# A change to a kernel

A Trainium2 kernel in raw Bass. Each change is traced through the code before it is run; then its result is given, and at the end why.

## The inputs

From the reference program:

~~~python
D_MODEL = 2048
BATCH = 1
SEQ = 256
DEPTH = 2
DEC_BATCH = 8
DEC_SEQ = 8
PAST_LEN = 2048
PAGE_SIZE = 128
EXPAND = 2
E_WIDTH = EXPAND * D_MODEL
N_A = DEPTH // 2
N_B = DEPTH - N_A
DK_A = 128
H_A = D_MODEL // DK_A
DV_A = E_WIDTH // H_A
HD_B = 64
H_B = E_WIDTH // HD_B
KV_B = H_B // 8
G_B = H_B // KV_B
WINDOW = 128
N_META = 16
CHUNK = 16
EPS = 1e-6
NEG_BIG = -1e30
TINY = 1e-30
kernel_name = 'yoco_hgrn2_swa_sink_alibi_step'
_drawn_inputs = setup_inputs
def setup_inputs(seed: int = 0) -> dict:
    key = jax.random.key(seed)
    ks = jax.random.split(key, 20)
    f32 = jnp.float32
    wb = min(WINDOW, PAST_LEN)
    za = 2 * H_A * DK_A + 2 * E_WIDTH
    def nrm(k, shape, s):
        return s * jax.random.normal(k, shape, f32)
    return {
        'x_prompt': nrm(ks[0], (BATCH, SEQ, D_MODEL), 1.0),
        'x_sample': nrm(ks[1], (DEC_BATCH, DEC_SEQ, D_MODEL), 1.0),
        'state_hgrn': nrm(ks[2], (N_A, DEC_BATCH, H_A, DK_A, DV_A), 0.3),
        'cache_k': nrm(ks[3], (DEC_BATCH, wb, KV_B, HD_B), 1.0),
        'cache_v': nrm(ks[4], (DEC_BATCH, wb, KV_B, HD_B), 1.0),
        'meta_tokens': nrm(ks[5], (N_META, D_MODEL), 1.0),
        'norm_a': 1.0 + nrm(ks[6], (N_A, D_MODEL), 0.02),
        'w_in_a': nrm(ks[7], (N_A, D_MODEL, za), D_MODEL ** -0.5),
        'lb_a': nrm(ks[8], (N_A, H_A * DK_A), 0.5),
        'onorm_a': 1.0 + nrm(ks[9], (N_A, DV_A), 0.02),
        'w_out_a': nrm(ks[10], (N_A, E_WIDTH, D_MODEL), E_WIDTH ** -0.5),
        'norm_kv': 1.0 + nrm(ks[11], (D_MODEL,), 0.02),
        'w_kv': nrm(ks[12], (D_MODEL, 2 * KV_B * HD_B), D_MODEL ** -0.5),
        'norm_b': 1.0 + nrm(ks[13], (N_B, D_MODEL), 0.02),
        'w_in_b': nrm(ks[14], (N_B, D_MODEL, 2 * E_WIDTH), D_MODEL ** -0.5),
        'sink_b': nrm(ks[15], (N_B, H_B), 0.5),
        'w_out_b': nrm(ks[16], (N_B, E_WIDTH, D_MODEL), E_WIDTH ** -0.5),
        'norm_f': 1.0 + nrm(ks[17], (D_MODEL,), 0.02),
    }
def setup_inputs(seed=0):
    import zlib
    import numpy as np
    out = dict(_drawn_inputs(seed))
    spreads = {}
    factors = {'state_hgrn': 3.06,
     'onorm_a': 5.207,
     'norm_kv': 2.914,
     'norm_b': 8.0,
     'sink_b': 26.523,
     'norm_f': 7.96}
    for name, (base, spread) in spreads.items():
        noise = np.random.default_rng([zlib.crc32(name.encode()), seed]).standard_normal(out[name].shape)
        drawn = base * np.exp(spread * noise) if base else spread * noise
        out[name] = __import__('jax').numpy.asarray(drawn.astype(out[name].dtype))
    for name, factor in factors.items():
        out[name] = (out[name] * factor).astype(out[name].dtype)
    return out
~~~

## The kernel

This version passes the check below. Parts that the changes do not touch are left out, as marked.

~~~python
import numpy as np
import concourse.bass as bass
from concourse import mybir
from contextlib import ExitStack
F32 = mybir.dt.float32
F32R = mybir.dt.float32r
ACT = mybir.ActivationFunctionType
ALU = mybir.AluOpType
AX = mybir.AxisListType
P = 128
D = 2048
META, SEQ, NB, TS = 16, 256, 8, 8
TP = META + SEQ
T = TP + NB * TS
TQ = T - META
KT = D // P
H = 16
DV = 256
ET = 2 * KT
KV, G, HD = 8, 8, 64
WIN = 128
EPS = 1e-6
BIG = 1e30
SLAB = 4
SLAB_W = SLAB * 256
RING = 4
SLABS_H = 3 * KT // SLAB
SLABS_OUT = ET // SLAB
SLABS_KV = 4 * KT // SLAB
SLABS_G = 4 * KT // SLAB
BASE_OUT_A = H * SLABS_H
BASE_KV = BASE_OUT_A + (D // 256) * SLABS_OUT
BASE_B = BASE_KV + SLABS_KV
BASE_OUT_B = BASE_B + KV * SLABS_G
N_SLABS = BASE_OUT_B + (D // 256) * SLABS_OUT
TAIL = T - 2 * P
TAILP = TP - 2 * P
LEVELS = 7
LV_TOKENS = [T, T, T, TP, 2 * P, 2 * P, 2 * P]
TOT_LEN = [T, T // 2, T // 4, T // 8, TP // 16, 2 * P // 32, 2 * P // 64, 2]
TOT_AT = [0] + [sum(TOT_LEN[1:l]) for l in range(1, LEVELS + 1)]
TOT_N = sum(TOT_LEN[1:])
QS_W = TAIL + TS
UNITS = G + 2
SCORES = 5
NKEYS = META + P
SC = NKEYS + 2 * P
SS = WIN + NB * TS
C_MASK = 0
C_MASK3 = C_MASK + (LEVELS + 1) * P
C_ROWS = C_MASK3 + 5 * TAIL
C_IDENT = C_ROWS + NB + 1
C_ONES = C_IDENT + P
C_ALL1 = C_ONES + P
C_DIST = 0
C_DIST_S = C_DIST + SC
C_SLOPE = C_DIST_S + 2 * SS
C_SLOPE_S = C_SLOPE + G
C_ALL2 = C_SLOPE_S + 2
UNUSED = 2 * KT * T - (2 * T + KV * T + C_ALL2 + KV * (G + 2) + 16 * P + NB * WIN + T + 4 * TQ + 4 * NB * TS + G + 2)
def tables():
    t1 = np.zeros((P, C_ALL1), np.float32)
    s, t = np.arange(P)[:, None], np.arange(P)[None, :]
    for n, l in enumerate([6, 5, 4, 3, 2, 1, 0]):
        t1[:, C_MASK + n * P:C_MASK + (n + 1) * P] = ((s ^ t) >> l == 1) & (t > s)
    t1[:, C_MASK + LEVELS * P:C_MASK + (LEVELS + 1) * P] = s == t
# ... lines 67 to 78 left out
    for at, q0, k0, n in ((C_DIST, META, 0, NKEYS), (C_DIST + NKEYS, META + P, META, 2 * P)):
# ... lines 80 to 83 left out
    for half in range(2):
        at = C_DIST_S + half * SS
# ... lines 86 to 96 left out
def trunk(nc, x_in, w_in, s0_in, cv_in, ckd_in, vec_in, sink_in, t1_in, t2_in, ckold_in, cvold_in,
          y_out, st_prompt, st_sample, k_out, v_out, ckold_out, cvold_out):
    stack = ExitStack()
    def sb(name, shape, dt=F32, scope=None):
        return (scope or stack).enter_context(nc.sbuf_tensor(name, shape, dt))
    def sem(name):
        return stack.enter_context(nc.semaphore(name))
    with stack:
        raw = sb("raw", [P, RING, SLAB, 256])
        split = sb("split", [P, RING, 2, SLAB, 256], F32R)
        t1 = sb("t1", [P, C_ALL1])
        vec = sb("vec", [P, 4 * KT + 2])
        rstd = sb("rstd", [P, T])
        xT = sb("xT", [P, KT, T])
        ogin = sb("ogin", [P, 4, 2, T])
        sqo, sqsum = sb("sqo", [P, 2, T]), sb("sqsum", [P, 2, T])
        VA, VKV, VB, VF, VO = 0, KT, 2 * KT, 3 * KT, 4 * KT
        ident, ones = t1[:, C_IDENT:C_IDENT + P], t1[:, C_ONES:C_ONES + P]
        s1 = stack.enter_context(ExitStack())
        xnH, xnL = sb("xnH", [P, KT, T], F32R, s1), sb("xnL", [P, KT, T], F32R, s1)
        xn = sb("xn", [P, 2, T], F32, s1)
        qs, fs, ks, sigq = (sb(n, [P, T], F32, s1) for n in ("qs", "fs", "ks", "sigq"))
        qc = [sb(f"qc{l}", [P, T if l < 4 else TP], F32, s1) for l in range(LEVELS + 1)]
        kr = [ks] + [sb(f"kr{l}", [P, T if l < 4 else TP], F32, s1) for l in range(1, LEVELS + 1)]
        tot_all = sb("tot_all", [P, TOT_N], F32, s1)
        tot = [fs] + [tot_all[:, TOT_AT[l]:TOT_AT[l] + TOT_LEN[l]] for l in range(1, LEVELS + 1)]
        kx, kf = sb("kx", [P, P], F32, s1), sb("kf", [P, T], F32, s1)
        iT = sb("iT", [P, 2, T], F32, s1)
        V = sb("V", [P, 3, DV], F32, s1)
# ... lines 126 to 132 left out
        on = sb("on", [P, 3, DV], F32, s1)
# ... lines 134 to 137 left out
        sq_sum4, sq_new = ogin[:, 0:2].rearrange("p a b t -> p (a b) t"), ogin[:, 2:4].rearrange("p a b t -> p (a b) t")
        sq_new4 = [sq_new, S0[:].rearrange("p b e -> p (b e)")[:, 0:4 * T].rearrange("p (a t) -> p a t", a=4)]
        s1.close()
        s2 = stack.enter_context(ExitStack())
        ogH0, ogL0, ogH1, ogL1 = (sb(n, [P, KT, T], F32R, s2) for n in ("ogH0", "ogL0", "ogH1", "ogL1"))
        ogH, ogL = [ogH0, ogH1], [ogL0, ogL1]
        yst = sb("yst", [P, 4, TQ], F32, s2)
        s2.close()
        s3 = stack.enter_context(ExitStack())
        xkH, xkL = sb("xkH", [P, KT, T], F32R, s3), sb("xkL", [P, KT, T], F32R, s3)
        xk = sb("xk", [P, 2, T], F32, s3)
        kT = sb("kT", [P, KV, T], F32, s3)
        t2 = sb("t2", [P, C_ALL2], F32, s3)
        sinks = sb("sinks", [P, KV, G + 2], F32, s3)
        vtok = sb("vtok", [P, 4, 4 * P], F32, s3)
        ckT, kg = sb("ckT", [P, NB, WIN], F32, s3), sb("kg", [P, T], F32, s3)
        qT, qsam = sb("qT", [P, 4, TQ], F32, s3), sb("qsam", [P, NB, 4, TS], F32, s3)
# ... lines 155 to 158 left out
        cv, vg = sb("cv", [P, NB, HD], F32, s3), sb("vg", [P, 4, HD], F32, s3)
        sc, pT = sb("sc", [P, SCORES, SC], F32, s3), sb("pT", [P, 2, 4 * P], F32, s3)
# ... lines 161 to 163 left out
        pz = stack.enter_context(nc.psum_tensor("pz", [P, 4, 512], F32))
        RA0, RA1, RO, RT = (stack.enter_context(nc.psum_tensor(n, [P, 512], F32))
                            for n in ("RA0", "RA1", "RO", "RT"))
        scratch = nc.dram_tensor("og_scratch", [ET, P, T], F32, kind="Internal").ap()
# ... lines 168 to 179 left out
            "lev_done", "masked_ready", "att_ready", "cross_done", "cross_copied", "kfT_done",
            "kt_copied", "kts_ready", "vT_done", "v_copied", "o_done", "ssq_ready", "ms3_ready",
            "rs3_ready", "on_ready", "s0_scaled", "st_done", "sp_copied", "st_added", "g_sig",
            "g_ready", "oT_done", "og_ready", "og_stored", "st_stored", "sp_stored"))
        x_loaded = [sem(f"x_loaded{i}") for i in range(4)]
        og_loaded = [sem(f"og_loaded{i}") for i in range(4)]
        y_stored = [sem(f"y_stored{i}") for i in range(2)]
        (ogh_ready, ogl_ready, x_added, k_copied, k_spread, kv_stored, vtok_done, vtok_copied,
         sinks_ready, staged, ck_loaded, q_copied, qk_done, biased, max_ready, mm_ready, sm_ready,
         exp_ready, den_ready, rden_ready, p_ready, tr_done, pt_copied, pv_done, o_copied,
         g0_copied, gb_sig, gb_ready, ob_ready, slope_ready, y_ready, old_stored, vt_copied,
         obg_stored, qsam_ready, v_staged, ones_loaded, sq_made, sq_added,
         sqo_ready, sqsum_ready) = (sem(n) for n in (
            "ogh_ready", "ogl_ready", "x_added", "k_copied", "k_spread", "kv_stored", "vtok_done",
            "vtok_copied", "sinks_ready", "staged", "ck_loaded", "q_copied", "qk_done", "biased",
            "max_ready", "mm_ready", "sm_ready", "exp_ready", "den_ready", "rden_ready", "p_ready",
            "tr_done", "pt_copied", "pv_done", "o_copied", "g0_copied", "gb_sig", "gb_ready",
            "ob_ready", "slope_ready", "y_ready", "old_stored", "vt_copied", "obg_stored",
            "qsam_ready", "v_staged", "ones_loaded", "sq_made", "sq_added",
            "sqo_ready", "sqsum_ready"))
        def early(x, limit):
            return isinstance(x, int) and x < limit
        def load_slab(sp, g, s):
            if not early(g, RING):
                sp.wait_ge(w_lo, g - RING + 1)
            sp.dma_start(raw[:, s % RING], w_in[bass.ds(g, 1)].rearrange("a p n -> p (a n)")
                         ).then_inc(w_loaded[s % RING], 16)
        def split_hi(act, g, s, turn):
            act.wait_ge(w_loaded[s % RING], 16 * (turn + 1))
            if not early(g, RING):
                act.wait_ge(mm_done, g - RING + 1)
            nc.scalar.activation(split[:, s % RING, 0], raw[:, s % RING], ACT.Copy).then_inc(w_hi, 1)
        def split_lo(dve, g, s):
            dve.wait_ge(w_hi, g + 1)
            nc.vector.tensor_tensor(split[:, s % RING, 1], raw[:, s % RING],
                                    split[:, s % RING, 0].bitcast(F32), ALU.subtract).then_inc(w_lo, 1)
        def products(pe, g, s, kt0, bank, high, low, n, first, last):
            pe.wait_ge(w_lo, g + 1)
# ... lines 218 to 228 left out
        def root_dve(dve, c, n):
            dve.wait_ge(sq_used, c + 1)
            nc.vector.tensor_scalar(rstd[:, 0:n], RA0[:, 0:n], 1.0 / D, EPS, ALU.mult, ALU.add).then_inc(ms_ready, 1)
            dve.wait_ge(root_ready, c + 1)
            nc.vector.reciprocal(rstd[:, 0:n], rstd[:, 0:n]).then_inc(rstd_ready, 1)
            dve.wait_ge(rstd_ready, c + 1)
        def root_act(act, c, n):
            act.wait_ge(ms_ready, c + 1)
            nc.scalar.activation(rstd[:, 0:n], rstd[:, 0:n], ACT.Sqrt).then_inc(root_ready, 1)
        def sums_before(c):
            return 1 + (D // 256 - 1) * (c - 1) if c else 0
        def sum_squares(pe, c, n):
            for buf in (sqsum, sqo) if c else (sqsum,):
                if buf is sqsum:
                    pe.wait_ge(sqsum_ready, sums_before(c + 1))
                else:
                    pe.wait_ge(sq_ready, c)
                for e in range(2):
                    done = nc.tensor.matmul(RA0[:, 0:n], ones, buf[:, e, 0:n], start=buf is sqsum and e == 0,
                                            stop=(buf is sqo or c == 0) and e == 1)
            done.then_inc(sq_used, 1)
        def scaled(dve, ft, slot, done, buf, gcol, c0, n):
            if not early(done, 2):
                dve.wait_ge(xl_ready, done - 1)
            nc.vector.scalar_tensor_tensor(buf[:, slot, 0:n], xT[:, ft, c0:c0 + n], vec[:, gcol + ft:gcol + ft + 1],
                                           rstd[:, c0:c0 + n], ALU.mult, ALU.mult).then_inc(xn_ready, 1)
        def scaled_hi(act, ft, slot, done, buf, high, n):
            act.wait_ge(xn_ready, done + 1)
            nc.scalar.activation(high[:, ft, 0:n], buf[:, slot, 0:n], ACT.Copy).then_inc(xh_ready, 1)
        def scaled_lo(dve, ft, slot, done, buf, high, low, n):
            dve.wait_ge(xh_ready, done + 1)
            nc.vector.tensor_tensor(low[:, ft, 0:n], buf[:, slot, 0:n], high[:, ft, 0:n].bitcast(F32),
                                    ALU.subtract).then_inc(xl_ready, 1)
        def normalise_dve(dve, made, buf, gcol, high, low, c0, n, tiles):
            for ft in tiles:
                scaled(dve, ft, ft % 2, made + ft, buf, gcol, c0, n)
                if ft % 2:
                    scaled_lo(dve, ft - 1, 0, made + ft - 1, buf, high, low, n)
                    scaled_lo(dve, ft, 1, made + ft, buf, high, low, n)
        def normalise_act(act, made, buf, high, n, tiles):
            for ft in tiles:
                scaled_hi(act, ft, ft % 2, made + ft, buf, high, n)
        def pair_source(held, c, n):
            return ogin[:, c % 4, :, 0:n] if c < ET // 2 - len(held) else held[c - ET // 2][:, :, 0:n]
        def pair(x, c, n):
            return x[2 * c // KT][:, 2 * c % KT:2 * c % KT + 2, 0:n]
        block = stack.enter_context(nc.Block())
        @block.sync
        def _(sp):
# ... lines 278 to 344 left out
            def group_round(n):
                for s in range(SLABS_G):
# ... lines 347 to 356 left out
                    if s == 13 and not early(n, 1):
                        sp.wait_ge(ob_ready, n)
                        sp.dma_start(scratch[bass.ds(4 * n - 4, 4), :, 0:TQ].rearrange("a p n -> p a n"), gate[:]
                                     ).then_inc(obg_stored, 16)
            group_round(0)
            with sp.Fori(1, KV) as n:
                group_round(n)
            for s in range(RING):
                load_slab(sp, BASE_OUT_B + s, s)
            sp.wait_ge(obg_stored, 16 * (KV - 1))
            first_out_rounds(BASE_OUT_B, ET // 2, 2, TQ, lambda: None)
            with sp.Fori(2, D // 256) as j:
                for s in range(SLABS_OUT):
                    load_slab(sp, BASE_OUT_B + SLABS_OUT * j + s, s)
            for f in range(0, KT, 2):
                sp.wait_ge(y_ready, f + 2)
                i = f // 2 % 2
                sp.dma_start(y_out[f:f + 2].rearrange("a p n -> p a n"), yst[:, 2 * i:2 * i + 2]).then_inc(y_stored[i], 16)
            for i in range(2):
                sp.wait_ge(y_stored[i], 16 * KT // 4)
            sp.wait_ge(st_stored, 16 * H)
            sp.wait_ge(sp_stored, 16 * H)
            sp.wait_ge(kv_stored, 32)
            sp.wait_ge(obg_stored, 16 * (KV - 1))
            sp.wait_ge(old_stored, 32)
        @block.gpsimd
        def _(pool):
            nc.gpsimd.memset(Qs[:], 0.0)
            nc.gpsimd.memset(attX[:], 0.0)
            for i, value in enumerate((1.0 / DV, EPS, -0.5)):
                nc.gpsimd.memset(norm_const[:, i], value)
            nc.gpsimd.memset(ssq[:], 0.0).then_inc(zeroed, 1)
            pool.dma_start(ckold_out, ckold_in).then_inc(old_stored, 16)
            pool.dma_start(cvold_out, cvold_in).then_inc(old_stored, 16)
            pool.wait_ge(ones_loaded, 16)
            def keep(out, x):
                one = t1[0:x.shape[0], C_ONES:C_ONES + 1]
                for _ in range(len(x.shape) - 2):
                    one = one.unsqueeze(2)
                return nc.gpsimd.tensor_tensor(out, x, one.broadcast_to(list(x.shape)), ALU.mult)
            def tail(h):
                pool.wait_ge(ssq_ready, h + 1)
                nc.gpsimd.tensor_tensor(ms3[:, 0], ssq[:], norm_const[:, 0], ALU.mult).then_inc(ms3_ready, 1)
                pool.wait_ge(ms3_ready, 2 * h + 1)
                nc.gpsimd.tensor_tensor(ms3[:, 1], ms3[:, 0], norm_const[:, 1], ALU.add).then_inc(ms3_ready, 1)
                pool.wait_ge(ms3_ready, 2 * h + 2)
                nc.gpsimd.tensor_tensor(rs3[:], ms3[:, 1], norm_const[:, 2], ALU.pow).then_inc(rs3_ready, 1)
            def head(h):
                for l in range(LEVELS):
                    n, b = LV_TOKENS[l], 1 << l
                    if l == 0:
                        pool.wait_ge(qc0_ready, h + 1)
                    else:
                        pool.wait_ge(lev_mul, LEVELS * h + l)
                        pool.wait_ge(lev_copied, LEVELS * h + l)
                    def halves(x, which):
                        return x[:, 0:n].rearrange("p (b two h) -> p b two h", two=2, h=b)[:, :, which]
                    keep(halves(qc[l + 1], 0), halves(qc[l], 0))
                    nc.gpsimd.tensor_copy(halves(kr[l + 1], 1), halves(kr[l], 1)).then_inc(lev_copied, 1)
                pool.wait_ge(lev_copied, LEVELS * (h + 1))
                keep(kf[:, 2 * P:TP], kr[4][:, 2 * P:TP])
                nc.gpsimd.tensor_copy(kf[:, TP:T], kr[3][:, TP:T]).then_inc(kft_copied, 1)
                pool.wait_ge(kt_copied, h + 1)
                nc.gpsimd.tensor_tensor(kts[0:TAIL], kt[0:TAIL, 2:3].broadcast_to([TAIL, NB + 1, P]),
                                        t1[0:TAIL, C_ROWS:C_ROWS + NB + 1].unsqueeze(2).broadcast_to([TAIL, NB + 1, P]),
                                        ALU.mult).then_inc(kts_ready, 1)
                pool.wait_ge(o_done, 2 * (h + 1))
                nc.gpsimd.tensor_tensor(S0[:], S0[:], tot[3][:, TP // 8:TP // 8 + NB].unsqueeze(2).broadcast_to([P, NB, DV]),
                                        ALU.mult).then_inc(s0_scaled, 1)
                tail(h)
            head(0)
            with pool.Fori(1, H) as h:
                head(h)
            def stage(n):
                if not early(n, 1):
                    pool.wait_ge(qk_done, UNITS * n)
                    pool.wait_ge(sm_ready, UNITS * n)
                keep(kg[:].unsqueeze(1), kT[:, bass.ds(n, 1)])
                nc.gpsimd.tensor_copy(sinkg[:].unsqueeze(1), sinks[:, bass.ds(n, 1)]).then_inc(staged, 1)
                if not early(n, 1):
                    pool.wait_ge(pv_done, UNITS * n)
                keep(vg[:, 1:3], vtok[:, 1:3, bass.ds(n * HD, HD)])
                nc.gpsimd.tensor_copy(vg[0:META, 0:1], vtok[0:META, 0:1, bass.ds(n * HD, HD)])
                nc.gpsimd.tensor_copy(vg[0:NB * TS, 3:4], vtok[0:NB * TS, 3:4, bass.ds(n * HD, HD)]).then_inc(v_staged, 1)
                pool.wait_ge(q_copied, 2 * (n + 1))
                for w in range(4):
                    done = keep(qsam[:, :, w], qT[:, w, SEQ:TQ].rearrange("p (b t) -> p b t", t=TS))
                done.then_inc(qsam_ready, 1)
            pool.wait_ge(k_spread, 64)
            pool.wait_ge(vtok_copied, 4)
            pool.wait_ge(sinks_ready, 1)
            stage(0)
            with pool.Fori(1, KV) as n:
                stage(n)
        @block.scalar
        def _(act):
            act.dma_start(t1[:, C_ROWS:], t1_in[:, C_ROWS:]).then_inc(ones_loaded, 16)
            act.dma_start(vec[:], vec_in).then_inc(vec_loaded, 16)
            for c in range(1, 4):
                act.wait_ge(x_loaded[c], 16)
                if c == 3:
                    act.wait_ge(sq_added, 2)
                nc.scalar.activation(sq_new4[(c - 1) % 2], xT[:, 4 * c:4 * c + 4], ACT.Square).then_inc(sq_made, 1)
            act.dma_start(t1[:, 0:C_ROWS], t1_in[:, 0:C_ROWS]).then_inc(t1_loaded, 16)
            act.wait_ge(sq_added, 4)
            act.dma_start(S0[:].rearrange("p b e -> p (b e)"), s0_in[0]).then_inc(s0_loaded, 16)
            root_act(act, 0, T)
            for s in range(RING):
                split_hi(act, s, s, 0)
                normalise_act(act, 0, xn, xnH, T, range(4 * s, 4 * s + 4))
            def finish_head(h, s):
                t = h - 1
                if s == 1:
                    act.wait_ge(cross_done, t + 1)
                    if not early(h, 2):
                        act.wait_ge(o_done, 2 * t)
                    nc.scalar.activation(att[:, 2], RO[:, 0:P], ACT.Copy)
                    nc.scalar.activation(attX[:, :, 0:TAILP], RO[:, P:P + 2 * TAILP].rearrange("p (a n) -> p a n", a=2),
                                         ACT.Copy).then_inc(cross_copied, 1)
                    act.wait_ge(kfT_done, t + 1)
                    nc.scalar.activation(kt[:, 0:2], RT[:, 0:2 * P].rearrange("p (a n) -> p a n", a=2), ACT.Copy)
                    nc.scalar.activation(kt[0:TAIL, 2], RT[0:TAIL, 2 * P:3 * P], ACT.Copy).then_inc(kt_copied, 1)
                if s == 2:
                    act.wait_ge(vT_done, 2 * (t + 1))
                    nc.scalar.activation(V[:, 0:2], RA0[:].rearrange("p (a n) -> p a n", a=2), ACT.Copy)
                    nc.scalar.activation(V[0:TAIL, 2], RA1[0:TAIL, 0:DV], ACT.Copy).then_inc(v_copied, 1)
                if s == 3:
                    act.wait_ge(mm_done, SLABS_H * h)
# ... lines 485 to 543 left out
            def out_projection(base, before, held, ready, overlaid, finish, n):
                def hooks(s):
                    if s == 3:
                        act.wait_ge(mm_done, base)
                        gather(before, (0, 1), held, ready, n)
                    finish(s)
                    if s == 3:
                        gather(before, (2, 3), held, ready, n)
                    if s == 6:
                        for semaphore, value in overlaid:
                            act.wait_ge(semaphore, value)
                    if 4 <= s < 10:
                        gather(before, (2 * s - 4, 2 * s - 3), held, ready, n)
                out_round(base, 0, hooks)
                out_round(base, 1, hooks)
                with act.Fori(2, D // 256) as j:
                    out_round(base, j)
            out_projection(BASE_OUT_A, 0, [og[:]], (og_ready, H), [(st_done, 5 * H), (s0_scaled, H)],
                           lambda s: finish_head(H, s), T)
            for s in range(RING):
                split_hi(act, BASE_KV + s, s, BASE_KV // RING)
            root_act(act, 1, T)
            normalise_act(act, KT, xk, xkH, T, range(KT))
            for s in range(RING, SLABS_KV):
                split_hi(act, BASE_KV + s, s, BASE_KV // RING + s // RING)
                if s in (7, 11):
                    j = s // 4 - 1
                    act.wait_ge(mm_done, BASE_KV + 4 * j + 4)
                    nc.scalar.activation(ktmp[:, 2 * j:2 * j + 2], pz[:, 2 * j:2 * j + 2, 0:T], ACT.Copy).then_inc(k_copied, 1)
                if s == 15:
                    act.wait_ge(mm_done, BASE_KV + 12)
                    nc.scalar.activation(vT[:, 0:2], pz[:, 0:2, 0:T], ACT.Copy).then_inc(vt_copied, 1)
            for s in range(RING):
                split_hi(act, BASE_B + s, s, BASE_B // RING)
                if s == 3:
                    act.wait_ge(mm_done, BASE_KV + SLABS_KV)
                    nc.scalar.activation(vT[:, 2:4], pz[:, 2:4, 0:T], ACT.Copy).then_inc(vt_copied, 1)
                normalise_act(act, 2 * KT, xk, xkH, TQ, range(4 * s, 4 * s + 4))
            act.wait_ge(vtok_done, 4)
            nc.scalar.activation(vtok[0:META, 0], RA0[0:META, :], ACT.Copy).then_inc(vtok_copied, 1)
            nc.scalar.activation(vtok[:, 1], RA1[:, :], ACT.Copy).then_inc(vtok_copied, 1)
            nc.scalar.activation(vtok[:, 2], RO[:, :], ACT.Copy).then_inc(vtok_copied, 1)
            nc.scalar.activation(vtok[0:NB * TS, 3], RT[0:NB * TS, :], ACT.Copy).then_inc(vtok_copied, 1)
            def exps(n, u):
                k, r = UNITS * n + u, u % SCORES
# ... lines 589 to 593 left out
                for part, i in parts:
                    nc.scalar.activation(part, part, ACT.Exp, bias=stat[:, r, 2, i:i + 1], scale=HD ** -0.5,
                                         accum_out=stat[:, r, 5, i:i + 1])
                nc.scalar.activation(stat[:, r, 4], stat[:, r, 3], ACT.Exp, scale=HD ** -0.5).then_inc(exp_ready, 1)
            def copy_p(n, u):
                k, r = UNITS * n + u, u % 2
# ... lines 600 to 623 left out
            def finish_group(n, s):
                for u in range(UNITS):
                    for at, what in ((15 + u, copy_o), (13 + u, copy_p), (10 + u, exps)):
                        if at == s + SLABS_G:
                            what(n - 1, u)
                if s == 3:
                    act.wait_ge(mm_done, BASE_B + SLABS_G * n)
                    act.wait_ge(g0_copied, n)
                    nc.scalar.activation(sgb[:, 0:2], gate[:, 0:2], ACT.Sigmoid)
                    nc.scalar.activation(sgb[:, 2:4], pz[:, 2:4, 0:TQ], ACT.Sigmoid).then_inc(gb_sig, 1)
            def group_round(n):
                for s in range(SLABS_G):
# ... lines 636 to 643 left out
                    if s in (7, 11):
                        j = s // 4 - 1
                        act.wait_ge(mm_done, BASE_B + SLABS_G * n + 4 * j + 4)
                        nc.scalar.activation(qT[:, 2 * j:2 * j + 2], pz[:, 2 * j:2 * j + 2, 0:TQ], ACT.Copy).then_inc(q_copied, 1)
                    if s == 15:
                        act.wait_ge(mm_done, BASE_B + SLABS_G * n + 12)
                        if not early(n, 1):
                            act.wait_ge(obg_stored, 16 * n)
                        nc.scalar.activation(gate[:, 0:2], pz[:, 0:2, 0:TQ], ACT.Copy).then_inc(g0_copied, 1)
            act.wait_ge(kv_stored, 32)
            group_round(0)
            with act.Fori(1, KV) as n:
                group_round(n)
            out_projection(BASE_OUT_B, ET // 2, [gate[:, 0:2], gate[:, 2:4]], (ob_ready, KV),
                           [(sm_ready, UNITS * KV), (v_staged, KV), (qsam_ready, KV)],
                           lambda s: finish_group(KV, s), TQ)
            root_act(act, 2, TQ)
        @block.vector
        def _(dve):
            quarters = [xT[:, 4 * c:4 * c + 4] for c in range(4)]
            dve.wait_ge(x_loaded[0], 16)
            nc.vector.tensor_tensor(sq_sum4, quarters[0], quarters[0], ALU.mult).then_inc(sq_added, 1)
            for c in range(1, 4):
# ... lines 667 to 669 left out
            dve.wait_ge(sq_added, 4)
            nc.vector.tensor_tensor(sqsum[:], sq_sum4[:, 0:2], sq_sum4[:, 2:4], ALU.add).then_inc(sqsum_ready, 1)
            root_dve(dve, 0, T)
            dve.wait_ge(vec_loaded, 16)
            for s in range(RING):
                split_lo(dve, s, s)
                normalise_dve(dve, 0, xn, VA, xnH, xnL, 0, T, range(4 * s, 4 * s + 4))
            dve.wait_ge(t1_loaded, 16)
            dve.wait_ge(zeroed, 1)
            def doubling(h, l):
                n, b = LV_TOKENS[l], 1 << l
                dve.wait_ge(lev_copied, LEVELS * h + l)
                dve.wait_ge(lev_mul, LEVELS * h + l)
                def halves(x, which):
                    return x[:, 0:n].rearrange("p (b two h) -> p b two h", two=2, h=b)[:, :, which]
                blocks = tot[l][:, 0:n // b].rearrange("p (b two) -> p b two", two=2)
                shape = [P, n // (2 * b), b]
                nc.vector.tensor_tensor(halves(qc[l + 1], 1), halves(qc[l], 1), blocks[:, :, 0:1].broadcast_to(shape), ALU.mult)
                nc.vector.tensor_tensor(halves(kr[l + 1], 0), halves(kr[l], 0), blocks[:, :, 1:2].broadcast_to(shape), ALU.mult)
                nc.vector.tensor_tensor(tot[l + 1][:, 0:n // (2 * b)], blocks[:, :, 0], blocks[:, :, 1], ALU.mult
                                        ).then_inc(lev_mul, 1)
# ... lines 691 to 786 left out
            def add_pair(base, c, j, bank, c0, n):
                at = (D // 256) * (c - 1) + j
                dve.wait_ge(mm_done, base + SLABS_OUT * (j + 1))
                x = xT[:, bass.ds(2 * j, 2), c0:c0 + n]
                nc.vector.tensor_tensor(x, x, pz[:, bank:bank + 2, 0:n], ALU.add).then_inc(x_added, 1)
                dve.wait_ge(x_added, at + 1)
                if early(j, 1):
                    nc.vector.tensor_tensor(sqsum[:, :, 0:n], x, x, ALU.mult).then_inc(sqsum_ready, 1)
                elif isinstance(j, int) and j == D // 256 - 1:
                    nc.vector.tensor_tensor(sqo[:, :, 0:n], x, x, ALU.mult).then_inc(sq_ready, 1)
                    return
                else:
                    nc.vector.tensor_tensor(sqo[:, :, 0:n], x, x, ALU.mult).then_inc(sqo_ready, 1)
                    dve.wait_ge(sqo_ready, (D // 256 - 2) * (c - 1) + j)
                    nc.vector.tensor_tensor(sqsum[:, :, 0:n], sqsum[:, :, 0:n], sqo[:, :, 0:n], ALU.add).then_inc(sqsum_ready, 1)
                dve.wait_ge(sqsum_ready, sums_before(c) + j + 1)
            def out_projection(base, c, held, finish, c0, n):
                def out_round(j, par, hooks=None):
                    for s in range(SLABS_OUT):
                        split_lo(dve, base + SLABS_OUT * j + s, s)
                        if hooks:
                            hooks(SLABS_OUT * j + s)
                        if s == 3 and not early(j, 1):
                            add_pair(base, c, j - 1, 2 * (1 - par), c0, n)
                def hooks(s):
                    before = ET // 2 * (c - 1)
                    if s == 3:
                        gather(before, (0, 1), held, n)
                    finish(s)
                    if s == 3:
                        gather(before, (2, 3), held, n)
                    if 4 <= s < 10:
                        gather(before, (2 * s - 4, 2 * s - 3), held, n)
                out_round(0, 0, hooks)
                out_round(1, 1, hooks)
                with dve.Fori(2, D // 256, 2) as j:
                    out_round(j, 0)
                    out_round(j + 1, 1)
            out_projection(BASE_OUT_A, 1, [og[:]], lambda s: finish_head(H, s), 0, T)
            for s in range(RING):
                split_lo(dve, BASE_KV + s, s)
            add_pair(BASE_OUT_A, 1, D // 256 - 1, 2, 0, T)
            root_dve(dve, 1, T)
            normalise_dve(dve, KT, xk, VKV, xkH, xkL, 0, T, range(KT))
            for s in range(RING, SLABS_KV):
                split_lo(dve, BASE_KV + s, s)
                if s == 15:
                    dve.wait_ge(sink_loaded, 16)
                    dve.wait_ge(t2_loaded, 16)
                    nc.vector.tensor_scalar(sinks[:], sinks[:], HD ** 0.5, None, ALU.mult).then_inc(sinks_ready, 1)
            for s in range(RING):
                split_lo(dve, BASE_B + s, s)
                dve.wait_ge(mm_done, BASE_KV + 13 + s)
                normalise_dve(dve, 2 * KT, xk, VB, xkH, xkL, META, TQ, range(4 * s, 4 * s + 4))
            def scores(n, u):
                k, r = UNITS * n + u, u % SCORES
                bank = RA0 if u % 2 == 0 else RA1
                dve.wait_ge(qk_done, k + 1)
                dve.wait_ge(staged, n + 1)
                if not early(k, SCORES):
# ... lines 847 to 879 left out
            def finish_group(n, s):
                for u in range(UNITS):
                    for at, what in ((11 + u, divide), (9 + u, scores)):
                        if at == s + SLABS_G:
                            what(n - 1, u)
                if s == 4:
                    dve.wait_ge(gb_sig, n)
                    nc.vector.tensor_tensor(gate[:, 0:2], gate[:, 0:2], sgb[:, 0:2], ALU.mult)
                    nc.vector.tensor_tensor(gate[:, 2:4], pz[:, 2:4, 0:TQ], sgb[:, 2:4], ALU.mult).then_inc(gb_ready, 1)
                if s == 8:
                    dve.wait_ge(o_copied, 5 * n)
                    dve.wait_ge(gb_ready, n)
                    nc.vector.tensor_tensor(gate[:], gate[:], ob[:], ALU.mult).then_inc(ob_ready, 1)
            def group_round(n):
                for s in range(SLABS_G):
# ... lines 895 to 902 left out
                    if s == 8 and not early(n, 1):
                        nc.vector.tensor_scalar(t2[:, C_SLOPE:C_ALL2], t2[:, C_SLOPE:C_ALL2], 0.5, None, ALU.mult
                                                ).then_inc(slope_ready, 1)
                        dve.wait_ge(slope_ready, n)
            group_round(0)
            with dve.Fori(1, KV) as n:
                group_round(n)
            out_projection(BASE_OUT_B, 2, [gate[:, 0:2], gate[:, 2:4]], lambda s: finish_group(KV, s), META, TQ)
            add_pair(BASE_OUT_B, 2, D // 256 - 1, 2, META, TQ)
            root_dve(dve, 2, TQ)
            for f in range(KT):
                if f >= 4 and f % 2 == 0:
                    dve.wait_ge(y_stored[f // 2 % 2], 16 * (f // 4))
                nc.vector.scalar_tensor_tensor(yst[:, f % 4], xT[:, f, META:T], vec[:, VF + f:VF + f + 1], rstd[:, 0:TQ],
                                               ALU.mult, ALU.mult).then_inc(y_ready, 1)
        @block.tensor
        def _(pe):
            pe.wait_ge(ones_loaded, 16)
            sum_squares(pe, 0, T)
            def levels(h, i):
                if i == 0:
# ... lines 924 to 1014 left out
            def finish_head(h, s):
                if s in (0, 1):
                    states(h - 1, 2 * s)
                    states(h - 1, 2 * s + 1)
                if s == 2:
                    states(h - 1, 4)
                if s == 3:
                    turn_back(h - 1)
# ... lines 1023 to 1047 left out
            def out_projection(base, c, free, free_next, before_first, finish, n):
                def out_round(j, par):
                    for s in range(SLABS_OUT):
                        if early(j, 1):
                            if s == 0:
                                before_first()
                                pe.wait_ge(*free)
                            pe.wait_ge(ogl_ready, ET // 2 * (c - 1) + 2 * s + 2)
                        if s == 0 and isinstance(j, int) and j == 1:
                            pe.wait_ge(*free_next)
                        if s == 0 and not early(j, 2):
                            pe.wait_ge(x_added, (D // 256) * (c - 1) + j - 1)
                        products(pe, base + SLABS_OUT * j + s, s, SLAB * s, 2 * par, ogH, ogL, n, s == 0, s == SLABS_OUT - 1)
                        if early(j, 1):
                            finish(s)
                out_round(0, 0)
                out_round(1, 1)
                with pe.Fori(2, D // 256, 2) as j:
                    out_round(j, 0)
                    out_round(j + 1, 1)
# ... lines 1068 to 1135 left out
            def value_products(n, u):
# ... lines 1137 to 1151 left out
                    nc.tensor.matmul(RO[half, P:2 * P], vg[:, 2], pT[:, r, 3 * P:4 * P], start=False, stop=True
                                     ).then_inc(pv_done, 1)
                    return
                half = slice(64 * (u - G), 64 * (u - G) + 64)
                for four in range(2):
                    c0, p0 = four * P, four * 2 * P
                    for j in range(4):
                        out, p = RO[half, c0 + 32 * j:c0 + 32 * j + 32], p0 + 32 * j
                        nc.tensor.matmul(out, cv[:, 4 * four + j], pT[:, r, p:p + 32], start=True, stop=False)
                        done = nc.tensor.matmul(out, vg[0:NB * TS, 3], pT[0:NB * TS, r, p + P:p + P + 32],
                                                start=False, stop=True)
                done.then_inc(pv_done, 1)
            def finish_group(n, s):
                for u in range(UNITS):
                    for at, what in ((11 + u, value_products), (9 + u, turn_p), (5 + u, score_products)):
                        if at == s + SLABS_G:
                            what(n - 1, u)
            def group_round(n):
                for s in range(SLABS_G):
                    if s == 0 and not early(n, 1):
                        pe.wait_ge(g0_copied, n)
                    if s == 4 and not early(n, 1):
                        pe.wait_ge(gb_ready, n)
                    if s == 4 and early(n, 1):
                        pe.wait_ge(vt_copied, 2)
                    if s in (8, 12):
                        pe.wait_ge(q_copied, 2 * n + s // 4 - 1)
# ... lines 1179 to 1195 left out
_OUTS = [("y", (KT, P, TQ)), ("st_prompt", (H, P, DV)), ("st_sample", (H, P, NB * DV)), ("k", (4, P, T)),
# ... lines 1197 to 1200 left out
def kernel(x_prompt, x_sample, state_hgrn, cache_k, cache_v, meta_tokens, norm_a, w_in_a, lb_a, onorm_a,
# ... lines 1202 to 1207 left out
    xp, xs, st, ck, cv, meta, na, wa, on, woa, nkv, wkv, nb, wb, sink, wob, nf = arr
# ... lines 1209 to 1225 left out
    vec = np.concatenate([a.reshape(-1, P).T for a in (na[0], nkv, nb[0], nf, on[0])], axis=1)
# ... lines 1227 to 1233 left out
    for name, a in (("x", x_in), ("w", w_in), ("s0", s0_in), ("ck", ckd), ("cv", cvd), ("vec", vec), ("sinks", sinks),
# ... lines 1235 to 1238 left out
        aps.append(nc.dram_tensor("in_" + name, a.shape, mybir.dt.from_np(a.dtype), kind="ExternalInput").ap())
    outs = [nc.dram_tensor("out_" + name, shape, F32, kind="ExternalOutput").ap() for name, shape in _OUTS]
# ... lines 1241 to 1243 left out
    y, sp, ss, k, v, ck_old, cv_old = (np.asarray(r["out_" + name]) for name, _ in _OUTS)
# ... lines 1245 to 1252 left out
~~~

## The check

Each version is built for the chip and then run in the instruction-level simulator with its race detector on. The run must end, and the outputs must be finite and agree with the reference within bounds. A version can fail by a data race, a semaphore race, a deadlock, NaN or inf, wrong values, a read of memory that it has not written, or a refusal by the build. The simulator fills memory that was never written with NaN and refuses most reads of bytes that still belong to an earlier tile.

## Change 1, to the kernel above

~~~diff
--- before.py
+++ after.py
@@ -57,7 +57,7 @@
 C_SLOPE = C_DIST_S + 2 * SS
 C_SLOPE_S = C_SLOPE + G
 C_ALL2 = C_SLOPE_S + 2
-UNUSED = 2 * KT * T - (2 * T + KV * T + C_ALL2 + KV * (G + 2) + 16 * P + NB * WIN + T + 4 * TQ + 4 * NB * TS + G + 2)
+UNUSED = 2 * KT * T - (KV * T + C_ALL2 + KV * (G + 2) + 16 * P + NB * WIN + T + 4 * TQ + 4 * NB * TS + G + 2)
 def tables():
     t1 = np.zeros((P, C_ALL1), np.float32)
     s, t = np.arange(P)[:, None], np.arange(P)[None, :]
@@ -109,12 +109,12 @@
         rstd = sb("rstd", [P, T])
         xT = sb("xT", [P, KT, T])
         ogin = sb("ogin", [P, 4, 2, T])
+        xn = ogin[:].rearrange("p a b t -> p (a b) t")
         sqo, sqsum = sb("sqo", [P, 2, T]), sb("sqsum", [P, 2, T])
         VA, VKV, VB, VF, VO = 0, KT, 2 * KT, 3 * KT, 4 * KT
         ident, ones = t1[:, C_IDENT:C_IDENT + P], t1[:, C_ONES:C_ONES + P]
         s1 = stack.enter_context(ExitStack())
         xnH, xnL = sb("xnH", [P, KT, T], F32R, s1), sb("xnL", [P, KT, T], F32R, s1)
-        xn = sb("xn", [P, 2, T], F32, s1)
         qs, fs, ks, sigq = (sb(n, [P, T], F32, s1) for n in ("qs", "fs", "ks", "sigq"))
         qc = [sb(f"qc{l}", [P, T if l < 4 else TP], F32, s1) for l in range(LEVELS + 1)]
         kr = [ks] + [sb(f"kr{l}", [P, T if l < 4 else TP], F32, s1) for l in range(1, LEVELS + 1)]
@@ -141,11 +141,10 @@
         s2 = stack.enter_context(ExitStack())
         ogH0, ogL0, ogH1, ogL1 = (sb(n, [P, KT, T], F32R, s2) for n in ("ogH0", "ogL0", "ogH1", "ogL1"))
         ogH, ogL = [ogH0, ogH1], [ogL0, ogL1]
-        yst = sb("yst", [P, 4, TQ], F32, s2)
+        y = sb("y", [P, KT, TQ], F32, s2)
         s2.close()
         s3 = stack.enter_context(ExitStack())
         xkH, xkL = sb("xkH", [P, KT, T], F32R, s3), sb("xkL", [P, KT, T], F32R, s3)
-        xk = sb("xk", [P, 2, T], F32, s3)
         kT = sb("kT", [P, KV, T], F32, s3)
         t2 = sb("t2", [P, C_ALL2], F32, s3)
         sinks = sb("sinks", [P, KV, G + 2], F32, s3)
@@ -183,20 +182,20 @@
             "g_ready", "oT_done", "og_ready", "og_stored", "st_stored", "sp_stored"))
         x_loaded = [sem(f"x_loaded{i}") for i in range(4)]
         og_loaded = [sem(f"og_loaded{i}") for i in range(4)]
-        y_stored = [sem(f"y_stored{i}") for i in range(2)]
+        y_ready = [sem(f"y_ready{i}") for i in range(4)]
         (ogh_ready, ogl_ready, x_added, k_copied, k_spread, kv_stored, vtok_done, vtok_copied,
          sinks_ready, staged, ck_loaded, q_copied, qk_done, biased, max_ready, mm_ready, sm_ready,
          exp_ready, den_ready, rden_ready, p_ready, tr_done, pt_copied, pv_done, o_copied,
-         g0_copied, gb_sig, gb_ready, ob_ready, slope_ready, y_ready, old_stored, vt_copied,
+         g0_copied, gb_sig, gb_ready, ob_ready, slope_ready, y_stored, old_stored, vt_copied,
          obg_stored, qsam_ready, v_staged, ones_loaded, sq_made, sq_added,
-         sqo_ready, sqsum_ready) = (sem(n) for n in (
+         sqo_ready, sqsum_ready, xg_ready) = (sem(n) for n in (
             "ogh_ready", "ogl_ready", "x_added", "k_copied", "k_spread", "kv_stored", "vtok_done",
             "vtok_copied", "sinks_ready", "staged", "ck_loaded", "q_copied", "qk_done", "biased",
             "max_ready", "mm_ready", "sm_ready", "exp_ready", "den_ready", "rden_ready", "p_ready",
             "tr_done", "pt_copied", "pv_done", "o_copied", "g0_copied", "gb_sig", "gb_ready",
-            "ob_ready", "slope_ready", "y_ready", "old_stored", "vt_copied", "obg_stored",
+            "ob_ready", "slope_ready", "y_stored", "old_stored", "vt_copied", "obg_stored",
             "qsam_ready", "v_staged", "ones_loaded", "sq_made", "sq_added",
-            "sqo_ready", "sqsum_ready"))
+            "sqo_ready", "sqsum_ready", "xg_ready"))
         def early(x, limit):
             return isinstance(x, int) and x < limit
         def load_slab(sp, g, s):
@@ -247,27 +246,24 @@
                     done = nc.tensor.matmul(RA0[:, 0:n], ones, buf[:, e, 0:n], start=buf is sqsum and e == 0,
                                             stop=(buf is sqo or c == 0) and e == 1)
             done.then_inc(sq_used, 1)
-        def scaled(dve, ft, slot, done, buf, gcol, c0, n):
-            if not early(done, 2):
-                dve.wait_ge(xl_ready, done - 1)
-            nc.vector.scalar_tensor_tensor(buf[:, slot, 0:n], xT[:, ft, c0:c0 + n], vec[:, gcol + ft:gcol + ft + 1],
-                                           rstd[:, c0:c0 + n], ALU.mult, ALU.mult).then_inc(xn_ready, 1)
-        def scaled_hi(act, ft, slot, done, buf, high, n):
-            act.wait_ge(xn_ready, done + 1)
-            nc.scalar.activation(high[:, ft, 0:n], buf[:, slot, 0:n], ACT.Copy).then_inc(xh_ready, 1)
-        def scaled_lo(dve, ft, slot, done, buf, high, low, n):
-            dve.wait_ge(xh_ready, done + 1)
-            nc.vector.tensor_tensor(low[:, ft, 0:n], buf[:, slot, 0:n], high[:, ft, 0:n].bitcast(F32),
-                                    ALU.subtract).then_inc(xl_ready, 1)
-        def normalise_dve(dve, made, buf, gcol, high, low, c0, n, tiles):
+        def normalise_dve(dve, made, gcol, c0, n, tiles):
             for ft in tiles:
-                scaled(dve, ft, ft % 2, made + ft, buf, gcol, c0, n)
-                if ft % 2:
-                    scaled_lo(dve, ft - 1, 0, made + ft - 1, buf, high, low, n)
-                    scaled_lo(dve, ft, 1, made + ft, buf, high, low, n)
-        def normalise_act(act, made, buf, high, n, tiles):
+                if made + ft >= 4:
+                    dve.wait_ge(xl_ready, made + ft - 3)
+                nc.vector.scalar_tensor_tensor(xn[:, ft % 4, 0:n], xT[:, ft, c0:c0 + n], vec[:, gcol + ft:gcol + ft + 1],
+                                               rstd[:, c0:c0 + n], ALU.mult, ALU.mult).then_inc(xn_ready, 1)
+        def normalise_act(act, made, high, n, tiles):
             for ft in tiles:
-                scaled_hi(act, ft, ft % 2, made + ft, buf, high, n)
+                act.wait_ge(xn_ready, made + ft + 1)
+                nc.scalar.activation(high[:, ft, 0:n], xn[:, ft % 4, 0:n], ACT.Copy).then_inc(xh_ready, 1)
+        def result(engine, c):
+            engine.tensor_tensor(y[:, 4 * c:4 * c + 4], xT[:, 4 * c:4 * c + 4, META:T],
+                                 rstd[:, 0:TQ].unsqueeze(1).broadcast_to([P, 4, TQ]), ALU.mult).then_inc(y_ready[c], 1)
+        def normalise_pool(pool, made, high, low, n):
+            for ft in range(KT):
+                pool.wait_ge(xh_ready, made + ft + 1)
+                nc.gpsimd.tensor_tensor(low[:, ft, 0:n], xn[:, ft % 4, 0:n], high[:, ft, 0:n].bitcast(F32),
+                                        ALU.subtract).then_inc(xl_ready, 1)
         def pair_source(held, c, n):
             return ogin[:, c % 4, :, 0:n] if c < ET // 2 - len(held) else held[c - ET // 2][:, :, 0:n]
         def pair(x, c, n):
@@ -368,12 +364,10 @@
             with sp.Fori(2, D // 256) as j:
                 for s in range(SLABS_OUT):
                     load_slab(sp, BASE_OUT_B + SLABS_OUT * j + s, s)
-            for f in range(0, KT, 2):
-                sp.wait_ge(y_ready, f + 2)
-                i = f // 2 % 2
-                sp.dma_start(y_out[f:f + 2].rearrange("a p n -> p a n"), yst[:, 2 * i:2 * i + 2]).then_inc(y_stored[i], 16)
-            for i in range(2):
-                sp.wait_ge(y_stored[i], 16 * KT // 4)
+            for c in (0, 1, 3, 2):
+                sp.wait_ge(y_ready[c], 1)
+                sp.dma_start(y_out[4 * c:4 * c + 4].rearrange("a p n -> p a n"), y[:, 4 * c:4 * c + 4]).then_inc(y_stored, 16)
+            sp.wait_ge(y_stored, 64)
             sp.wait_ge(st_stored, 16 * H)
             sp.wait_ge(sp_stored, 16 * H)
             sp.wait_ge(kv_stored, 32)
@@ -386,6 +380,7 @@
             for i, value in enumerate((1.0 / DV, EPS, -0.5)):
                 nc.gpsimd.memset(norm_const[:, i], value)
             nc.gpsimd.memset(ssq[:], 0.0).then_inc(zeroed, 1)
+            normalise_pool(pool, 0, xnH, xnL, T)
             pool.dma_start(ckold_out, ckold_in).then_inc(old_stored, 16)
             pool.dma_start(cvold_out, cvold_in).then_inc(old_stored, 16)
             pool.wait_ge(ones_loaded, 16)
@@ -427,6 +422,8 @@
             head(0)
             with pool.Fori(1, H) as h:
                 head(h)
+            normalise_pool(pool, KT, xkH, xkL, T)
+            normalise_pool(pool, 2 * KT, xkH, xkL, TQ)
             def stage(n):
                 if not early(n, 1):
                     pool.wait_ge(qk_done, UNITS * n)
@@ -442,12 +439,17 @@
                 for w in range(4):
                     done = keep(qsam[:, :, w], qT[:, w, SEQ:TQ].rearrange("p (b t) -> p b t", t=TS))
                 done.then_inc(qsam_ready, 1)
+            nc.gpsimd.memset(vg[:, 3], 0.0).then_inc(zeroed, 1)
+            pool.wait_ge(zeroed, 2)
             pool.wait_ge(k_spread, 64)
             pool.wait_ge(vtok_copied, 4)
             pool.wait_ge(sinks_ready, 1)
             stage(0)
             with pool.Fori(1, KV) as n:
                 stage(n)
+            pool.wait_ge(xg_ready, KT)
+            pool.wait_ge(rstd_ready, 3)
+            result(nc.gpsimd, 3)
         @block.scalar
         def _(act):
             act.dma_start(t1[:, C_ROWS:], t1_in[:, C_ROWS:]).then_inc(ones_loaded, 16)
@@ -463,7 +465,7 @@
             root_act(act, 0, T)
             for s in range(RING):
                 split_hi(act, s, s, 0)
-                normalise_act(act, 0, xn, xnH, T, range(4 * s, 4 * s + 4))
+                normalise_act(act, 0, xnH, T, range(4 * s, 4 * s + 4))
             def finish_head(h, s):
                 t = h - 1
                 if s == 1:
@@ -563,7 +565,7 @@
             for s in range(RING):
                 split_hi(act, BASE_KV + s, s, BASE_KV // RING)
             root_act(act, 1, T)
-            normalise_act(act, KT, xk, xkH, T, range(KT))
+            normalise_act(act, KT, xkH, T, range(KT))
             for s in range(RING, SLABS_KV):
                 split_hi(act, BASE_KV + s, s, BASE_KV // RING + s // RING)
                 if s in (7, 11):
@@ -578,7 +580,7 @@
                 if s == 3:
                     act.wait_ge(mm_done, BASE_KV + SLABS_KV)
                     nc.scalar.activation(vT[:, 2:4], pz[:, 2:4, 0:T], ACT.Copy).then_inc(vt_copied, 1)
-                normalise_act(act, 2 * KT, xk, xkH, TQ, range(4 * s, 4 * s + 4))
+                normalise_act(act, 2 * KT, xkH, TQ, range(4 * s, 4 * s + 4))
             act.wait_ge(vtok_done, 4)
             nc.scalar.activation(vtok[0:META, 0], RA0[0:META, :], ACT.Copy).then_inc(vtok_copied, 1)
             nc.scalar.activation(vtok[:, 1], RA1[:, :], ACT.Copy).then_inc(vtok_copied, 1)
@@ -657,6 +659,13 @@
             out_projection(BASE_OUT_B, ET // 2, [gate[:, 0:2], gate[:, 2:4]], (ob_ready, KV),
                            [(sm_ready, UNITS * KV), (v_staged, KV), (qsam_ready, KV)],
                            lambda s: finish_group(KV, s), TQ)
+            for f in range(KT):
+                if f == 0:
+                    act.wait_ge(sqsum_ready, sums_before(3))
+                if f == KT - 2:
+                    act.wait_ge(sq_ready, 2)
+                nc.scalar.activation(xT[:, f, META:T], xT[:, f, META:T], ACT.Copy, scale=vec[:, VF + f:VF + f + 1]
+                                     ).then_inc(xg_ready, 1)
             root_act(act, 2, TQ)
         @block.vector
         def _(dve):
@@ -673,7 +682,7 @@
             dve.wait_ge(vec_loaded, 16)
             for s in range(RING):
                 split_lo(dve, s, s)
-                normalise_dve(dve, 0, xn, VA, xnH, xnL, 0, T, range(4 * s, 4 * s + 4))
+                normalise_dve(dve, 0, VA, 0, T, range(4 * s, 4 * s + 4))
             dve.wait_ge(t1_loaded, 16)
             dve.wait_ge(zeroed, 1)
             def doubling(h, l):
@@ -827,7 +836,7 @@
                 split_lo(dve, BASE_KV + s, s)
             add_pair(BASE_OUT_A, 1, D // 256 - 1, 2, 0, T)
             root_dve(dve, 1, T)
-            normalise_dve(dve, KT, xk, VKV, xkH, xkL, 0, T, range(KT))
+            normalise_dve(dve, KT, VKV, 0, T, range(KT))
             for s in range(RING, SLABS_KV):
                 split_lo(dve, BASE_KV + s, s)
                 if s == 15:
@@ -837,7 +846,7 @@
             for s in range(RING):
                 split_lo(dve, BASE_B + s, s)
                 dve.wait_ge(mm_done, BASE_KV + 13 + s)
-                normalise_dve(dve, 2 * KT, xk, VB, xkH, xkL, META, TQ, range(4 * s, 4 * s + 4))
+                normalise_dve(dve, 2 * KT, VB, META, TQ, range(4 * s, 4 * s + 4))
             def scores(n, u):
                 k, r = UNITS * n + u, u % SCORES
                 bank = RA0 if u % 2 == 0 else RA1
@@ -910,11 +919,9 @@
             out_projection(BASE_OUT_B, 2, [gate[:, 0:2], gate[:, 2:4]], lambda s: finish_group(KV, s), META, TQ)
             add_pair(BASE_OUT_B, 2, D // 256 - 1, 2, META, TQ)
             root_dve(dve, 2, TQ)
-            for f in range(KT):
-                if f >= 4 and f % 2 == 0:
-                    dve.wait_ge(y_stored[f // 2 % 2], 16 * (f // 4))
-                nc.vector.scalar_tensor_tensor(yst[:, f % 4], xT[:, f, META:T], vec[:, VF + f:VF + f + 1], rstd[:, 0:TQ],
-                                               ALU.mult, ALU.mult).then_inc(y_ready, 1)
+            dve.wait_ge(xg_ready, KT - 4)
+            for c in range(3):
+                result(nc.vector, c)
         @block.tensor
         def _(pe):
             pe.wait_ge(ones_loaded, 16)
@@ -1155,11 +1162,11 @@
                 half = slice(64 * (u - G), 64 * (u - G) + 64)
                 for four in range(2):
                     c0, p0 = four * P, four * 2 * P
+                    nc.tensor.matmul(RO[half, c0:c0 + P], vg[:, 3], pT[:, r, p0 + P:p0 + 2 * P], start=True, stop=True)
                     for j in range(4):
-                        out, p = RO[half, c0 + 32 * j:c0 + 32 * j + 32], p0 + 32 * j
-                        nc.tensor.matmul(out, cv[:, 4 * four + j], pT[:, r, p:p + 32], start=True, stop=False)
-                        done = nc.tensor.matmul(out, vg[0:NB * TS, 3], pT[0:NB * TS, r, p + P:p + P + 32],
-                                                start=False, stop=True)
+                        done = nc.tensor.matmul(RO[half, c0 + 32 * j:c0 + 32 * j + 32], cv[:, 4 * four + j],
+                                                pT[:, r, p0 + 32 * j:p0 + 32 * j + 32], start=False, stop=True,
+                                                skip_group_check=True)
                 done.then_inc(pv_done, 1)
             def finish_group(n, s):
                 for u in range(UNITS):
~~~

### Trace

1. The hunks, in order.
- `UNUSED` loses its `2 * T` term, so the filler grows by 672 words.
- `xn` becomes a view of `ogin`; the s1 tensor of 2*T words goes, so later s1 tensors move down 672 words (2688 bytes).
- `yst` [P,4,TQ] becomes `y` [P,KT,TQ]; `xk` is dropped.
- Semaphores: `y_ready` x4, `y_stored` x1, new `xg_ready`.
- Normalisation uses four slots; the low part moves to GpSimd. `result` is added.
- SP stores four blocks of `y`.
- Pool gains three `normalise_pool` calls, a memset of `vg[:, 3]` and `result(nc.gpsimd, 3)`.
- ACT scales `xT` in place by `vec`; DVE makes blocks 0 to 2.
- `value_products` for sample units: one 128-column matmul starts the sum, then four add.

2. Space. `y` ends at 4*KT*T + KT*TQ = 21504 + 5120 = 26624 words, 106496 bytes above the scope base. The shown permanent tensors sum to 16384 + 32768 + 6756 + 264 + 1344 + 21504 + 10752 + 5376 = 95148. The total is 201644 bytes against about 212992 usable by the Trainium skill's SBUF page. That leaves about 11 KB above `y`.

3. Does the filler still put `cv` where it was? Before, `xk` took 2*T and `UNUSED` subtracted 2*T. Now neither does. The other terms are `kT`, `t2`, `sinks`, `vtok` (16*P), `ckT`, `kg`, `qT`, `qsam` and G + 2. The filler's own line is left out, but the arithmetic keeps later s3 offsets fixed.

4. The s1 shift. `ogH1` and `ogL1` cover words 10752 to 21504 of the scope, so 672 more words of s1 fall under `ogL1`. `V` now ends about 8100 words above `xnL`'s end; what follows is in lines 126 to 132, left out. Pairs 8 to 15 are gathered from s = 6, and at s = 6 ACT waits on `[(st_done, 5 * H), (s0_scaled, H)]`. That covers the last state products and the scaling of `S0`. Whether a tensor used later, such as a store source or `ms3`, now falls inside cannot be settled from the printed lines. It stays an open risk without a finding.

5. `xn` over `ogin`, first use. `sq_sum4` and `sq_new` lie there. DVE reads `sq_sum4` into `sqsum`, PE waits for `sqsum_ready`, and `root_dve` waits for `sq_used`, so the first `xn` write comes after. ACT's writes of `sq_new` were consumed under `sq_made` and `sq_added`. Closed by `dve.wait_ge(sq_used, c + 1)`.

6. The slot ring. Tile 4 waits for `xl_ready` 1, meaning tile 0's low part is finished on Pool, which itself waited for ACT's high part. Tile 15 waits for 12, so tile 11 is done and slot 3 is free. In the KV pass ft = 0 waits for 13: tile 12, slot 0. In the B pass ft = 0 waits for 29: tile 28, also slot 0. The counts agree.

7. Do og loads hit a live `xn`? The pairs for the A projection come after all heads, whose products consumed `xnL`. KV normalisation begins after `root_dve(dve, 1, T)`, after every gather fed a projection that `add_pair` waited for. The B loads follow `sp.wait_ge(obg_stored, 16 * (KV - 1))`, far beyond the last low part. `load_pairs` and `first_out_rounds` are left out.

8. Can the move to Pool hang? The opening Pool instructions are memsets, then 16 waits on `xh_ready`. ACT needs `xn_ready` from DVE; DVE needs Pool only four tiles back. `split_lo` for the first four slabs needs ACT's `w_hi`, and ACT runs the same interleave. No cycle. Before the KV pass Pool ends `head(15)`, whose `ssq_ready` comes from ACT's work in the A projection, ahead of ACT's part in the KV pass. The B pass overwrites `xkH` only after `dve.wait_ge(mm_done, BASE_KV + 13 + s)`, and Pool follows through `xh_ready`.

9. Operands on Pool: `xn`, `high` and `low` are all SBUF, so the ban on PSUM is not touched. Output stays F32R, as on DVE.

10. `vg[:, 3]`: the memset writes all 128 rows, and `pool.wait_ge(zeroed, 2)` finishes it before `stage(0)` copies rows 0 to 63. DVE's `zeroed` >= 1 cannot be met by the second increment, because Pool reaches it only after DVE has normalised all three passes.

11. Rows 64 to 127 of `pT` in the new matmul: zero times NaN would be NaN. Blocks read are `p0 + P` to `p0 + 2 * P`, that is blocks 1 and 3 of slot u % 2. Regular units 6 and 7 use the same slots before units 8 and 9. Block 3 is read over all rows by `pT[:, r, 3 * P:4 * P]`, so it was filled. Block 1 depends on `copy_p` and the left-out lines of `value_products`; meta being `vg[0:META, 0:1]` and first among the NKEYS keys fits block 0 as the short one and block 1 as the full one. This is support, not proof.

12. PSUM bits. The first matmul with `start=True` clears the bank for two quadrants, then sets columns c0 to c0 + 127. The four additions cover exactly those columns, 32 each. For `four` = 1 the clear drops the bits of columns 0 to 127, whose sums are already complete; the data stay, as the Trainium skill's PSUM page states. The sum is the same products in another order.

13. Final scaling. `sums_before(3)` = 1 + 7*2 = 15, reached when j = 6 has squared tiles 12 and 13; ACT then scales tiles 0 to 13. Tiles 14 and 15 wait for `sq_ready` 2, the square of j = 7. No later reader wants unscaled `xT`: PE sums `sqsum` and `sqo`. ACT reaches `root_act` after these, and DVE's `ms_ready` does not wait on them, so no hang. A [P,1] scale is an operand the ScalarE page allows; `vec` was loaded before DVE's first use, on which ACT depends.

14. `result`: DVE waits for `xg_ready` 12 (tiles 0 to 11) and has `rstd_ready` 3 from `root_dve`. Pool waits for 16 and 3. `y` overlays `cv`, `sc` and perhaps `gate`; all their readers precede the projection whose squares gave `rstd`. Each store waits for its own `y_ready[c]`, and `y_stored` reaches 4*16 = 64.

15. Weighing: no printed line shows a fault. The riskiest new access is the full-height read of `pT` against `vg[:, 3]`, closed for `vg` by the memset of all 128 rows and for `pT` by the earlier regular units. The s1 shift under `ogL1` is second, guarded by the `overlaid` waits. The forecast is a pass, with doubt left for the unseen allocations.

Verdict before the run: it passes the check (chance of passing: 75 in 100).

### Result

The version passed the check.

## Why change 1 passed

A near version failed with a data race:

~~~text
RaceCondition: Serialization hazard (Pool instruction with Q7 core 4 writing SBUF partitions 64-79 then Pool instruction with Q7 core 0 writing SBUF partitions 64-79): the earlier instruction is Pool instruction #397 and engine Pool is only synchronized with Pool instructions through #393 when the current instruction issues; two Q7 cores both reading, or both writing, the same 16 SBUF partitions at the same time can corrupt data and hang the Pool engine (seen on trn2 hardware). Make the Pool engine wait for the earlier instruction's completion before it issues the current one.
Earlier instruction:
[cut]
~~~

From that version to this one:

~~~diff
--- before.py
+++ after.py
@@ -440,5 +440,6 @@
                     done = keep(qsam[:, :, w], qT[:, w, SEQ:TQ].rearrange("p (b t) -> p b t", t=TS))
                 done.then_inc(qsam_ready, 1)
-            nc.gpsimd.memset(vg[NB * TS:P, 3], 0.0)
+            nc.gpsimd.memset(vg[:, 3], 0.0).then_inc(zeroed, 1)
+            pool.wait_ge(zeroed, 2)
             pool.wait_ge(k_spread, 64)
             pool.wait_ge(vtok_copied, 4)
~~~

The easiest place to break is the new Pool memset right behind the `normalise_pool` calls. Pool never waits for its own last `xl_ready`: tile 47 of the B pass waits for `xh_ready` 48, behind which DVE had waited for `xl_ready` 44, so only tile 43 is known finished. Four instructions stay open, the same gap as the message's #397 and #393. The pair is likely the last `low[:, ft, 0:n]` write and the memset.

The near version wrote `vg[NB * TS:P, 3]`, starting at partition 64. Cores count from the operand's start, so its core 0 writes partitions 64-79 while core 4 of the earlier instruction, starting at 0, may still write them. The message gives this rule; it needs no shared bytes.

`nc.gpsimd.memset(vg[:, 3], 0.0).then_inc(zeroed, 1)` starts at 0, so each 16 partitions stay with one core, which by the GpSimd page of the Trainium skill takes its next share only after the last. The full height now overlaps the copy into `vg[0:NB * TS, 3:4]`; `pool.wait_ge(zeroed, 2)` orders that. Full height without the wait: not run.

On a chip. No chip run of this version is shown, and a pass in the simulator leaves that open.

The trace in hindsight. The forecast was right. Step 10 came nearest: it noted the full-height memset and the wait behind it, but checked only memset against `stage(0)`. The memset against the unfinished `normalise_pool` instructions ahead of it, where the near version failed, was never tested, nor was the start partition; step 9 tested only the memory.

Step 14 is false: "all their readers precede the projection". `finish_group(KV, s)` runs inside that projection's first two rounds, s = 0 to 15, and `gather` reads `gate` there; they precede the final `rstd`.

Step 4 (s1 shift), step 8 (`ssq_ready`) and step 11 (`pT` block 1) leaned on left-out lines or a guess; the pass settles them for the simulator.

To carry over. When a Pool instruction is added behind others that Pool has not waited for, compare start partitions: if the starts put different Q7 cores on the same 16 partitions, both reading or both writing, a completion wait or an explicit drain is needed even when the tensors are different.
